# Two-layer network with gated recurrence, neighbourhood attention, dense FFN and MoE

A Trainium2 kernel in Tile, and a series of changes to it. Each change is traced through the code, then its result is given.

The kernel runs two layers over 256 context and 256 latent tokens: `mixer` (gated recurrence and attention), then a dense `ffn` after layer 0, and routing with an eight-expert `moe` after layer 1. Most weights arrive through `load` into `raw` tiles, are split into rounded `hi` and remainder `lo` parts by the Activation and Vector engines, and are multiplied in three passes by `mm3` into PSUM banks. Most activations live in 36 slots of the tag `t2k`, which a tile takes at its first write and returns after its last access. Generators such as `proj`, `proj_v` and `glu` interleave the work in code order. Tracked accesses to each tile order the engines, and `issue_after` adds order on one engine.

## The inputs

The reference program's inputs, by name, type and shape:

~~~text
x: float32 [1, 256, 1024]
c: float32 [1, 1024]
ctx: float32 [1, 256, 1024]
c_ctx: float32 [1024]
ada_w: float32 [2, 1024, 6144]
ada_b: float32 [2, 6144]
mix_norm_g: float32 [2, 1024]
ffn_norm_g: float32 [2, 1024]
w_in: float32 [2, 1024, 2560]
w_out: float32 [2, 1024, 1024]
na_rpb: float32 [2, 8, 15, 31]
conv_w: float32 [2, 4, 512]
conv_b: float32 [2, 512]
lru_wa: float32 [2, 2, 8, 64, 64]
lru_ba: float32 [2, 2, 512]
lru_wx: float32 [2, 2, 8, 64, 64]
lru_bx: float32 [2, 2, 512]
lru_lam: float32 [2, 2, 512]
ffn_w1: float32 [1, 1024, 3584]
ffn_w3: float32 [1, 1024, 3584]
ffn_w2: float32 [1, 3584, 1024]
moe_router: float32 [1, 1024, 8]
moe_router_b: float32 [1, 8]
moe_w1: float32 [1, 8, 1024, 3584]
moe_w3: float32 [1, 8, 1024, 3584]
moe_w2: float32 [1, 8, 3584, 1024]
final_g: float32 [1024]
~~~

## The kernel

This version passes the check below. Parts that the changes do not touch are left out, as marked.

~~~python
from contextlib import ExitStack
import numpy as np
import concourse.bass as bass
import concourse.tile as tile
from concourse import mybir
F32 = mybir.dt.float32
F32R = mybir.dt.float32r
I32 = mybir.dt.int32
U32 = mybir.dt.uint32
AF = mybir.ActivationFunctionType
ALU = mybir.AluOpType
AX = mybir.AxisListType
PSUM = bass.MemoryType.PSUM
P = 128
D = 1024
ND = D // P
NCTX = 256
NLAT = 256
T = NCTX + NLAT
DEPTH = 2
HEADS = 8
HD = 64
GW = 64
KH, KW = 8, 16
ROWS = NLAT // GW
LRU = 512
NLT = LRU // P
FF = 3584
NF = FF // P
NG = 4
GF = NF // NG
NE = 8
SLOTS = 128
EPS = 1e-6
NEG = -1e30
S_C = 0
S_ADAB = S_C + ND * 2
S_MG = S_ADAB + DEPTH * 6 * ND
S_FG = S_MG + DEPTH * ND
S_LRU = S_FG + DEPTH * ND
NLP = 11
S_RT = S_LRU + DEPTH * NLT * NLP
S_N = S_RT + ND * 32
K_ID = 0
K_UT = K_ID + P
K_IO = K_UT + P
K_MASK = K_IO + P
K_SEL = K_MASK + GW
K_S8 = K_SEL + 4
K_S2 = K_S8 + NE
K_N = K_S2 + 2
def constants():
# ... lines 53 to 60 left out
    k[:, K_MASK:K_MASK + GW] = np.tile(np.where(ok, 0.0, NEG), (2, 1))
# ... lines 62 to 70 left out
def layout(i):
# ... lines 72 to 75 left out
    o["hT0"] = con(tok.reshape(T, ND, P).transpose(1, 2, 0))
    pt = lambda v: v.reshape(-1, P).T
    cols = [np.stack([pt(f["c_ctx"]), pt(f["c"][0])], -1).reshape(P, -1)]
    cols.append(pt(f["ada_b"]))
# ... lines 80 to 98 left out
    o["w_out"] = con(f["w_out"].reshape(DEPTH, ND, P, 4, 2, P).transpose(0, 3, 2, 4, 1, 5)).reshape(DEPTH, 4, P, 2048)
    lw = np.zeros((DEPTH, P, NLT, 2, 2, P), np.float32)
    for g, n in enumerate(("lru_wa", "lru_wx")):
        w = f[n].reshape(DEPTH, 2, NLT, 2, HD, HD).transpose(0, 3, 4, 1, 2, 5)
        for s in range(2):
            lw[:, s * HD:(s + 1) * HD, :, :, g, s * HD:(s + 1) * HD] = w[:, s].transpose(0, 1, 3, 2, 4)
    o["lruw"] = lw.reshape(DEPTH, P, 2048)
    r2, c, s, k = np.meshgrid(np.arange(2), np.arange(GW), np.arange(6), np.arange(GW), indexing="ij")
    dr = s - 2 - r2 + KH - 1
    dc = np.clip(k - c, -(KW - 1), KW - 1) + KW - 1
    b = f["na_rpb"][:, :, dr.reshape(P, 6, GW), dc.reshape(P, 6, GW)]
    o["bias"] = con(b.transpose(0, 2, 1, 3, 4)).reshape(DEPTH, P, HEADS * 6 * GW)
    up = np.stack([f["ffn_w1"][0], f["ffn_w3"][0]])
    o["ffn_up"] = con(up.reshape(2, ND, P, NF, P).transpose(3, 2, 0, 1, 4)).reshape(NF, P, 2048)
    o["ffn_dn"] = con(f["ffn_w2"][0].reshape(NG, GF, P, 4, 2, P).transpose(0, 3, 2, 4, 1, 5)).reshape(NG, 4, P, GF * 256)
    up = np.stack([f["moe_w1"][0], f["moe_w3"][0]], 1)
    o["moe_up"] = con(up.reshape(NE, 2, 2, 4, P, 7, 512).transpose(0, 5, 1, 2, 4, 3, 6)).reshape(NE, 28, P, 2048)
    o["moe_dn"] = con(f["moe_w2"][0].reshape(NE, 14, 2, P, D).transpose(0, 1, 3, 2, 4)).reshape(NE, 14, P, 2048)
    o["rows"] = con(np.stack([f["ada_b"][1, 5 * D:], f["final_g"]]))
    o["rb"] = con(f["moe_router_b"])
    o["consts"] = constants()
    return o
RAW, RAW2, BASE, KEEP, NHI = 6, 5, 36, 8, 4
LAG = 2
WARM = 18
SILU = 0
NH2 = 0
HEAT = (6, 4, 8)
F0, F1, F2, F3, F4 = 0, (2, 4), 16, (0, 4), (4, 4, 4)
JS = ((0, (5,), 0), (1, (1, 0, 2, 4, 3), 0), (1, (5,), 0))
EARLY = 4
AT = 0
PRE = 1
US = 2
FILL = (1.0, 2.0)
BANKS = {"acc": 3, "S": 3, "T": 2}
def chain(*gs):
    for g in gs:
        yield from g
class Trunk:
    def __init__(self, ctx, tc, a, out, dump=None):
        self.tc, self.nc, self.a, self.out, self.ctx = tc, tc.nc, a, out, ctx
        self.dump = dump or (lambda *_: None)
        self.n = self.nload = self.nhalf = 0
        self.late = None
        self.hn = [[None, None], [None, None]]
        self.total = [[None, None], [None, None]]
    def nm(self, s):
        self.n += 1
        return f"{s}{self.n}"
    def load(self, src, n=2048):
        if self.late is not None:
            self.nload += 1
        if self.late is not None and (self.nload - 1) % (RAW + RAW2) >= RAW:
            t = self.late.tile([P, 2048], F32, tag="raw2", name=self.nm("raw"), bufs=RAW2)
        else:
            t = self.wpool.tile([P, 2048], F32, tag="raw", name=self.nm("raw"), bufs=RAW)
        self.nc.sync.dma_start(t[:, :n], src)
        return t
    def early(self, src):
        ts = [self.t2k(nm="early") for _ in range(4)]
        for i, t in enumerate(ts):
            self.nc.sync.dma_start(t, src[:, i * 512:(i + 1) * 512])
        return ts
    def split_early(self, ts):
        out, self.his = [], []
        for i in range(2):
            hi, lo = self.pair()
            for j in range(2):
                r, c = ts[i * 2 + j], slice(j * 512, (j + 1) * 512)
                a = self.nc.scalar.activation(hi[:, c], r, AF.Copy)
                self.nc.vector.tensor_sub(lo[:, c], r, hi[:, c])
            self.his.append(a)
            out.append((hi, lo))
        return out
    def split_chunk(self, src, n=2048):
        if isinstance(src, list):
            return self.split_early(src)
        return self.split_raw(self.load(src, n), n)
    def pair(self):
        pool, tag, n = self.wpool, "", NHI
        if self.late is not None:
            self.nhalf += 1
            if (self.nhalf - 1) % (NHI + NH2) >= NHI:
                pool, tag, n = self.late, "2", NH2
        return [pool.tile([P, 1024], F32R, tag=t + tag, name=self.nm(t), bufs=n) for t in ("hi", "lo")]
    def split_hi(self, raw, n):
        m = n // 2
        out, self.his = [], []
        for i in range(2):
            hi, lo = self.pair()
            self.his.append(self.nc.scalar.activation(hi[:, :m], raw[:, i * m:(i + 1) * m], AF.Copy))
            out.append((hi, lo))
        return out
    def split_lo(self, out, raw, n):
        m = n // 2
        for i, (hi, lo) in enumerate(out):
            self.nc.vector.tensor_sub(lo[:, :m], raw[:, i * m:(i + 1) * m], hi[:, :m])
    def split_half(self, raw, i):
        hi, lo = self.pair()
        r = raw[:, i * 1024:(i + 1) * 1024]
        self.nc.scalar.activation(hi, r, AF.Copy)
        self.nc.vector.tensor_sub(lo, r, hi)
        return hi, lo
    def split_raw(self, raw, n):
        out = self.split_hi(raw, n)
        self.split_lo(out, raw, n)
        return out
    def bank(self, tag="acc"):
        return self.psum.tile([P, 512], F32, tag=tag, name=self.nm("ps"), bufs=BANKS[tag])
    def t2k(self, dt=F32, nm="t"):
        return self.base.tile([P, 512], dt, tag="t2k", name=self.nm(nm), bufs=BASE)
    def mm3(self, out, l, r, start, stop):
        mm = self.nc.tensor.matmul
        mm(out, lhsT=l[0], rhs=r[0], start=start, stop=False)
        mm(out, lhsT=l[0], rhs=r[1], start=False, stop=False)
        mm(out, lhsT=l[1], rhs=r[0], start=False, stop=stop)
    def split_act(self, src, n=512):
        hi, lo = self.t2k(F32R, "ah"), self.t2k(F32R, "al")
        self.nc.scalar.activation(hi[:, :n], src, AF.Copy)
        self.nc.vector.tensor_sub(lo[:, :n], src, hi[:, :n])
        return hi, lo
    def setup(self):
        nc, tc, a, ctx = self.nc, self.tc, self.a, self.ctx
        cp = self.cp
        self.small = cp.tile([P, S_N], F32, name="small")
        nc.sync.dma_start(self.small[:, :S_LRU], a["small"][:, :S_LRU])
        self.k = cp.tile([P, K_N], F32, name="k")
# ... lines 227 to 229 left out
        for d in range(ND):
            t = self.top.tile([P, T], F32, name=f"hT{d}")
# ... lines 232 to 235 left out
        self.ones = cp.tile([P, P], F32, name="ones")
# ... lines 237 to 240 left out
        self.epst = cp.tile([P, 1], F32, name="epst")
        nc.vector.memset(self.epst, EPS)
        self.sT = self.top.tile([P, ND, 32], F32, name="sT")
        nc.gpsimd.memset(self.sT, 0.0)
        nc.scalar.activation(self.sT[:, :, 0:2], self.small[:, S_C:S_C + 2 * ND].rearrange("p (d s) -> p d s", s=2), AF.Silu)
        self.ada = [cp.tile([P, 6, ND, 2], F32, name=f"ada{l}") for l in range(DEPTH)]
        self.gs = [cp.tile([P, 2, ND, 2], F32, name=f"gs{l}") for l in range(DEPTH)]
        self.adab = self.small[:, S_ADAB:S_MG].rearrange("p (l j d) -> p l j d", l=DEPTH, j=6)
        self.lp = self.small[:, S_LRU:S_LRU + DEPTH * NLT * NLP].rearrange("p (l t n) -> p l t n", l=DEPTH, n=NLP)
        self.g2row = cp.tile([P, D], F32, name="g2row")
    def preload(self, f, after):
        self.nc.scalar.activation(self.stat.tile([P, 4], F32, tag="mx", name=self.nm("mx"))[0:1, 0:1], after, f)
    def lru_par(self):
        nc, cp = self.nc, self.cp
        lp = self.lp
        v = nc.vector
        lam = lp[:, :, :, 9:11]
        shp = [P, DEPTH, NLT, 2]
        t = [cp.tile(shp, F32, name=f"lam{i}") for i in range(5)]
        v.scalar_tensor_tensor(t[0], lam, -1.0, lam, ALU.mult, ALU.max)
        nc.scalar.activation(t[1], t[0], AF.Exp, scale=-1.0)
        v.tensor_scalar(t[2], t[1], 2.0, None, ALU.add)
        v.reciprocal(t[2], t[2])
        v.tensor_mul(t[1], t[1], t[2])
        v.tensor_mul(t[2], t[1], t[1])
        v.tensor_scalar(t[3], t[2], 1.0 / 13, 1.0 / 11, ALU.mult, ALU.add)
        for c in (9, 7, 5, 3, 1):
            v.tensor_mul(t[3], t[3], t[2])
            v.tensor_scalar(t[3], t[3], 1.0 / c, None, ALU.add)
        v.tensor_mul(t[3], t[3], t[1])
        v.tensor_scalar(t[4], lam, -1.0, 0.0, ALU.mult, ALU.max)
        v.scalar_tensor_tensor(t[4], t[3], 2.0, t[4], ALU.mult, ALU.add)
        self.sp4 = cp.tile(shp, F32, name="sp4")
        self.sp4n = cp.tile(shp, F32, name="sp4n")
        v.tensor_scalar(self.sp4, t[4], 4.0, None, ALU.mult)
        v.tensor_scalar(self.sp4n, t[4], -4.0, None, ALU.mult)
        self.hb = cp.tile([P, DEPTH, NLT, 4], F32, name="hb")
        v.tensor_scalar(self.hb, lp[:, :, :, 5:9], 0.5, None, ALU.mult)
    def fast_ada(self):
        nc = self.nc
        t = self.t2k(F32R, "sr")[:, :ND * 32].rearrange("p (d s) -> p d s", s=32)
        nc.vector.tensor_copy(t, self.sT)
        nc.vector.tensor_sub(t[:, :, 2:4], self.sT[:, :, 0:2], t[:, :, 0:2])
        return t
# ... lines 285 to 346 left out
    def start(self, rs):
        more = lambda ds: [self.load(self.a["adaw"][0, d // 4, d % 4]) for d in ds]
        raws = [self.load(self.a["w_in"][0, 6])]
        self.adaf += more(range(1, 2))
        raws.append(self.load(self.a["w_in"][0, 7]))
        self.adaf += more(range(2, ND))
        self.nc.sync.dma_start(self.small[:, S_LRU:], self.a["small"][:, S_LRU:])
        ps = [self.bank(("acc", "S")[i // 2]) for i in range(4)]
        at = []
        self.ada_first(0)
        m = self.scaled(0, 0, 0, rs, 0)
        halves = self.split_hi(raws[0], 2048)
        at.append(self.mod1(0, 0, 0, 0, m))
        self.split_lo(halves, raws[0], 2048)
        for d in range(ND):
            w = slice(d * P, (d + 1) * P)
            if d + 1 < ND:
                self.ada_first(d + 1)
                m = self.scaled(0, 0, 0, rs, d + 1)
            for i, p in enumerate(ps):
                if len(halves) == i:
                    halves += self.split_raw(raws[1], 2048)
                hi, lo = halves[i]
                self.mm3(p, (hi[:, w], lo[:, w]), at[d], d == 0, d == ND - 1)
            if d + 1 < ND:
                at.append(self.mod1(0, 0, 0, d + 1, m))
        return at, ps
    def g2_rows(self, rows):
        nc = self.nc
        nc.sync.dma_start(self.g2row, self.a["rows"][0].partition_broadcast(P))
        for n in range(2):
            pb = self.bank("S")
            nc.tensor.matmul(pb, lhsT=self.sel[:, n * 2 + 1:n * 2 + 2].to_broadcast([P, P]), rhs=rows, start=True, stop=True)
            g = self.g2row[:, n * 512:(n + 1) * 512]
            nc.vector.tensor_tensor(g, pb, g, ALU.add)
    def stat_add(self, d, t0):
        nc = self.nc
        n = T - t0
        if d == 0:
            self.part = self.bank("T")
        sq = self.t2k(nm="sq")
        a = nc.scalar.activation(sq[:, :n], self.hT[d][:, t0:], AF.Square)
        if d == 0:
            with self.tc.issue_after(a.ins):
                self.preload(AF.Abs_reciprocal_sqrt, self.epst[0:1, 0:1])
        g = 32 * (d % 4)
        nc.tensor.matmul(self.part[g:g + 32, :n], lhsT=self.ones[:, :32], rhs=sq[:, :n], start=d < 4, stop=d >= 4, tile_position=(0, g))
# ... lines 394 to 409 left out
    def scaled(self, l, which, t0, rs, d):
        m = self.t2k(nm="xn")
        for s in range(t0 // NCTX, 2):
            c = slice(s * NCTX - t0, (s + 1) * NCTX - t0)
            self.nc.vector.scalar_tensor_tensor(m[:, c], self.hT[d][:, s * NCTX:(s + 1) * NCTX], self.gs[l][:, which, d, s:s + 1],
                                                rs[:, c], ALU.mult, ALU.mult)
        return m
    def mod1(self, l, which, t0, d, m, split=True):
        nc = self.nc
        hi = self.t2k(F32R if split else F32, "ah")
        cs = [(s, slice(s * NCTX - t0, (s + 1) * NCTX - t0)) for s in range(t0 // NCTX, 2)]
        sh = self.ada[l][:, 3 * which, d]
        for s, c in cs:
            nc.scalar.activation(hi[:, c], m[:, c], AF.Identity, bias=sh[:, s:s + 1])
        if not split:
            return hi
# ... lines 426 to 429 left out
    def modulate(self, l, which, t0, rs, split=True):
        outs = []
        nxt = self.scaled(l, which, t0, rs, 0)
        for d in range(ND):
            m = nxt
            if d + 1 < ND:
                nxt = self.scaled(l, which, t0, rs, d + 1)
            outs.append(self.mod1(l, which, t0, d, m, split))
        return outs
    def resid(self, l, g, d, src, t0):
        for s in range(t0 // NCTX, 2):
            h = self.hT[d][:, s * NCTX:(s + 1) * NCTX]
            self.nc.vector.scalar_tensor_tensor(h, src[:, s * NCTX - t0:(s + 1) * NCTX - t0], self.ada[l][:, g, d, s:s + 1], h,
                                                ALU.mult, ALU.add)
    def first(self, halves, at, n, t0, evac):
        ps = [self.bank() for _ in halves]
        for k in range(ND):
            w = slice(k * P, (k + 1) * P)
            for p, (hi, lo) in zip(ps, halves):
                self.mm3(p[:, :n], (hi[:, w], lo[:, w]), (at[k][0][:, t0:t0 + n], at[k][1][:, t0:t0 + n]), k == 0, k == ND - 1)
        for i, p in enumerate(ps):
            evac(i, p[:, :n])
    def proj(self, l, mc, at, t0s, evacs, idx):
        for (hi, lo), t0, evac, i in zip(self.split_chunk(self.a["w_in"][l, mc]), t0s, evacs, idx):
            ps, n = self.bank(), T - t0
            for k in range(ND):
                w = slice(k * P, (k + 1) * P)
                self.mm3(ps[:, :n], (hi[:, w], lo[:, w]), (at[k][0][:, t0:], at[k][1][:, t0:]), k == 0, k == ND - 1)
                if k % 2:
                    yield
            evac(i, ps[:, :n])
    def proj_v(self, l, mc, at, vt):
        ch = self.split_chunk(self.a["w_in"][l, mc])
        for tt in range(4):
            ps = self.bank()
            for k in range(ND):
                hi, lo = ch[k // 4]
                w = slice(k % 4 * 256, (k % 4 + 1) * 256)
                t = slice(tt * P, (tt + 1) * P)
                self.mm3(ps[:, :256], (at[k][0][:, t], at[k][1][:, t]), (hi[:, w], lo[:, w]), k == 0, k == ND - 1)
                if k % 4 == 3:
                    yield
            self.nc.scalar.activation(vt[tt][:, (mc % 2) * 256:(mc % 2) * 256 + 256], ps[:, :256], AF.Copy)
    def conv(self, l, t, ps):
        nc = self.nc
        par = lambda i: self.lp[:, l, t, i:i + 1]
        pv = ps.rearrange("p (s c) -> p s c", s=2)
        u = self.t2k(nm="u")
        uv = u.rearrange("p (s c) -> p s c", s=2)
        nc.scalar.activation(u, ps, AF.Identity, scale=par(1), bias=par(4))
        for j, (o, i) in ((0, (slice(1, None), slice(0, NCTX - 1))), (2, (slice(0, NCTX - 1), slice(1, None))),
                          (3, (slice(0, NCTX - 2), slice(2, None)))):
            nc.vector.scalar_tensor_tensor(uv[:, :, o], pv[:, :, i], par(j), uv[:, :, o], ALU.mult, ALU.add)
        return u
    def gates(self, l, t, u, lw, u2=None):
        nc = self.nc
        st = []
        us = u2 or self.split_act(u)
        for d in range(2):
            th = []
            for g in range(2):
                ps = self.bank("S")
                o = slice((t % 2 * 4 + d * 2 + g) * P, (t % 2 * 4 + d * 2 + g + 1) * P)
                self.mm3(ps, (lw[0][:, o], lw[1][:, o]), us, True, True)
                x = self.t2k(nm="th")
                nc.scalar.activation(x, ps, AF.Tanh, scale=0.5, bias=self.hb[:, l, t, g * 2 + d:g * 2 + d + 1])
                th.append(x)
            a_, q = self.t2k(nm="a"), self.t2k(nm="q")
            sp, spn = self.sp4[:, l, t, d:d + 1], self.sp4n[:, l, t, d:d + 1]
            nc.scalar.activation(a_, th[0], AF.Exp, scale=spn, bias=spn)
            nc.scalar.activation(q, th[0], AF.Tanh, scale=sp, bias=sp)
            m = q
            nc.gpsimd.tensor_mul(th[0], a_, a_)
            nc.vector.scalar_tensor_tensor(m, th[0], 1.0, q, ALU.add, ALU.mult)
            iu = th[1]
            nc.vector.scalar_tensor_tensor(iu, th[1], 1.0, u, ALU.add, ALU.mult)
            st.append((t, d, a_, m, iu))
        return st
    def scan(self, st, ys):
        nc = self.nc
        for t, d, a_, m, iu in st:
            nc.scalar.activation(m, m, AF.Sqrt, scale=0.25)
        for t, d, a_, m, iu in st:
            nc.vector.tensor_mul(iu, iu, m)
            if d == 0:
                y = self.t2k(nm="yf")
                nc.vector.tensor_tensor_scan(y, a_, iu, 0.0, ALU.mult, ALU.add)
                ys[t] = y
            else:
                yb = self.t2k(nm="yb")
                nc.vector.tensor_tensor_scan(yb[:, NCTX - 1::-1], a_[:, NCTX - 1::-1], iu[:, NCTX - 1::-1], 0.0, ALU.mult, ALU.add)
                nc.vector.tensor_tensor_scan(yb[:, :NCTX - 1:-1], a_[:, :NCTX - 1:-1], iu[:, :NCTX - 1:-1], yb[:, 0:1], ALU.mult, ALU.add)
                nc.vector.tensor_add(ys[t], ys[t], yb)
    def attn(self, l, t0, q, k, v, bias, mix, fill):
        nc = self.nc
        n = T - t0
        units = [(ht, qt, hh) for ht in range(HEADS // 2) for qt in range(t0 // P, 4) for hh in range(2)]
        sm, po = {}, {}
        def scores(u):
            ht, qt, hh = u
            h = ht * 2 + hh
            r = slice(hh * HD, (hh + 1) * HD)
            lat = qt >= 2
            w = 4 * P if lat else 2 * P
            S = self.bank("S")
            self.mm3(S[:, :w], [x[r, qt * P - t0:(qt + 1) * P - t0] for x in q[ht]], [x[r, :w] for x in k[ht]], True, True)
            mx = self.stat.tile([P, 4], F32, tag="mx", name=self.nm("mx"))
            nc.vector.tensor_reduce(mx[:, 0:1], S[:, :NCTX], AX.X, ALU.min)
            if lat:
                b0 = (2 - 2 * (qt - 2)) * GW
                nc.vector.tensor_tensor_reduce(S[:, NCTX:], S[:, NCTX:], bias[h][:, b0:b0 + NLAT], 1.0, mx[:, 0:1],
                                               ALU.add, ALU.min, mx[:, 1:2])
            p = self.t2k(nm="p")
            nc.scalar.activation(p[:, :w], S[:, :w], AF.Exp, bias=mx[:, 1:2] if lat else mx[:, 0:1], scale=-1.0,
                                 accum_out=mx[:, 2:3])
            nc.vector.reciprocal(mx[:, 3:4], mx[:, 2:3])
            nc.vector.tensor_scalar(p[:, :w], p[:, :w], mx[:, 3:4], None, ALU.mult)
            sm[u] = p
        def turn(u):
            w = 4 * P if u[1] >= 2 else 2 * P
            p = sm[u]
            tp = self.bank("T")
            for i in range(0, w, P):
                nc.tensor.transpose(tp[:, i:i + P], p[:, i:i + P], self.ident)
            pt = self.t2k(nm="pt")
            nc.scalar.activation(pt[:, :w], tp[:, :w], AF.Copy)
            sm[u] = pt
        def weigh(ua, ub):
            ht, qt, _ = ua
            if ht not in po:
                po[ht] = self.bank("acc")
            nk = 4 if qt >= 2 else 2
            for kt in range(nk):
                for hh, u in enumerate((ua, ub)):
# ... lines 564 to 571 left out
        for i in range(m + LAG + 4):
# ... lines 573 to 579 left out
            j -= 2
            if j >= 0 and j % 2 and j < m:
                weigh(units[j - 1], units[j])
            credit += FILL[l]
# ... lines 584 to 586 left out
    def mixer(self, l, filler):
        nc = self.nc
        t0 = 0 if l == 0 else NCTX
        n = T - t0
        if l:
            filler(F3[0])
        rs = self.stat_end(0)
        if l:
            filler(F3[1])
        us, u2 = [None] * NLT, [None] * NLT
        def ev_x(t, ps):
            us[t] = self.conv(l, t, ps)
            u2[t] = self.split_act(us[t]) if t >= US else None
        kT, qT, ys = [None] * 4, [None] * 4, [None] * NLT
        def ev_k(t, ps):
            kT[t] = [self.top.tile([P, 512], F32R, tag="k", name=self.nm(x), bufs=4) for x in ("kh", "kl")]
            nc.scalar.activation(kT[t][0], ps, AF.Copy)
            nc.vector.tensor_sub(kT[t][1], ps, kT[t][0])
        def ev_q(t, ps):
            qT[t] = [self.t2k(F32R, nm=x)[:, :n] for x in ("qh", "ql")]
            nc.scalar.activation(qT[t][0], ps, AF.Copy, scale=-(HD ** -0.5))
            nc.vector.scalar_tensor_tensor(qT[t][1], ps, -(HD ** -0.5), qT[t][0], ALU.mult, ALU.subtract)
        def qk(t):
            return self.proj(l, t, at, (t0, 0), (ev_q, ev_k), (t, t))
        def run(g):
            for _ in g:
                pass
        if l == 0:
            at, ps = self.start(rs)
            gk = qk(0)
            next(gk)
            for t in range(NLT):
                ev_x(t, ps[t])
            self.lru_par()
        else:
            at = self.modulate(l, 0, 0, rs)
            self.first(self.split_chunk(self.a["w_in"][l, 6]), at, T, 0, ev_x)
            run(self.proj(l, 7, at, (0, 0), (ev_x, ev_x), (2, 3)))
            gk = qk(0)
        lw = self.load(self.a["lruw"][l])
        run(gk)
        filler(F4[0])
        lh = self.split_half(lw, 0)
        st = self.gates(l, 0, us[0], lh, u2[0]) + self.gates(l, 1, us[1], lh, u2[1])
        run(qk(1))
        vt = [self.top.tile([P, 512], F32, tag="v", name=self.nm("v"), bufs=4) for _ in range(4)]
        gv = self.proj_v(l, 4, at, vt)
        next(gv)
        self.scan(st, ys)
        filler(F4[1])
        lh = self.split_half(lw, 1)
        st = self.gates(l, 2, us[2], lh, u2[2]) + self.gates(l, 3, us[3], lh, u2[3])
        run(gv)
        mix = [None] * ND
        def ev_g(t, ps):
            g = self.t2k(nm="g")
            nc.scalar.activation(g[:, :n], ps, AF.Gelu_apprx_tanh)
            nc.vector.tensor_mul(g[:, :n], g[:, :n], ys[t][:, t0:])
            mix[4 + t] = self.split_act(g[:, :n], n)
        fl = chain(self.proj_v(l, 5, at, vt), qk(2), qk(3), *(self.proj(l, 8 + i, at, (t0, t0), (ev_g, ev_g), (2 * i, 2 * i + 1)) for i in range(2)))
        if PRE:
            next(fl)
        self.scan(st, ys)
        filler(F4[2])
        mk = self.k[:, None, K_MASK:K_MASK + GW].to_broadcast([P, 6, GW])
        bs = []
        for h in range(HEADS):
            b = self.top.tile([P, 6 * GW], F32, tag="bias", name=self.nm("bias"), bufs=4)
            nc.sync.dma_start(b[:, :6 * GW], self.a["bias"][l, :, h * 6 * GW:(h + 1) * 6 * GW])
            bv = b[:, :6 * GW].rearrange("p (s c) -> p s c", c=GW)
            nc.vector.scalar_tensor_tensor(bv, bv, -1.0, mk, ALU.mult, ALU.subtract)
            bs.append(b)
        self.attn(l, t0, qT, kT, vt, bs, mix, lambda: next(fl, None))
        run(fl)
        for c in range(4):
            if l == DEPTH - 1 and c == AT:
                self.ahead = [self.early(self.a["moe_up"][0, RAW + i]) for i in range(EARLY)]
            for m, (hi, lo) in enumerate(self.split_chunk(self.a["w_out"][l, c])):
                ps = self.bank()
                for k in range(ND):
                    w = slice(k * P, (k + 1) * P)
                    self.mm3(ps[:, :n], (hi[:, w], lo[:, w]), (mix[k][0][:, :n], mix[k][1][:, :n]), k == 0, k == ND - 1)
                self.resid(l, 2, c * 2 + m, ps, t0)
                self.stat_add(c * 2 + m, t0)
            if l == 0:
                filler(1)
            if l == DEPTH - 1 and c == 2:
                self.turn_h(0)
    def ffn(self, filler):
        nc = self.nc
        filler(F1[0])
        rs = self.stat_end(0)
        self.sr = self.fast_ada()
        filler(F1[1])
        a2 = self.modulate(0, 1, 0, rs)
        for g in range(NG):
            gt = []
            def glu(h1, h3):
                s = self.top.tile([P, 512], F32, tag="k", name=self.nm("s"), bufs=4)
                nc.scalar.activation(s, h1, AF.Silu)
                nc.vector.tensor_mul(s, s, h3)
                gt.append(self.split_act(s))
            for f in range(GF):
                src = self.a["ffn_up"][g * GF + f]
                h = []
                if g == 0 and f == 0:
                    self.first(self.split_chunk(src), a2, T, 0, lambda i, ps: h.append(ps))
                    glu(*h)
                else:
                    for i, (hi, lo) in enumerate(self.split_chunk(src)):
                        ps = self.bank(("acc", "S")[i])
                        for k in range(ND):
# ... lines 699 to 702 left out
                if 1 <= g * GF + f <= F0 or NF - 2 - F2 <= g * GF + f < NF - 2:
                    filler(1)
            for c in range(4):
                for m, (hi, lo) in enumerate(self.split_chunk(self.a["ffn_dn"][g, c], GF * 256)):
# ... lines 707 to 713 left out
    def heat(self, n, after):
        hot = self.hot
        with self.tc.issue_after(after.ins):
            for _ in range(n):
                after = self.nc.tensor.matmul(hot[:, :2 * P], lhsT=self.ur[:, :P], rhs=self.ur[:, :2 * P], start=True, stop=True)
        return after
    def route(self, filler):
# ... lines 721 to 726 left out
        rs = self.stat_end(NCTX, AF.Silu)
        filler(24)
        self.hot = self.bank("acc")
        self.heat(HEAT[0], self.turn_h(1))
        a2 = self.modulate(1, 1, NCTX, rs, split=False)
        rt = self.small[:, S_RT:S_RT + ND * 32].rearrange("p (d e) -> p d e", e=32)
        rb = mp.tile([P, NE], F32, name="rb")
# ... lines 734 to 736 left out
        self.msk = mp.tile([P, 2, NE], F32, name="msk")
        mr = mp.tile([P, 2, NE], F32R, name="mskr")
        self.gate = mp.tile([P, 2, NE], F32, name="gate")
        self.rank = mp.tile([P, 2, NE], F32, name="rank")
        io8 = self.k[:, None, K_IO:K_IO + NE].to_broadcast([P, 2, NE])
        wide = lambda x: x.to_broadcast([P, 2, NE])
        pq = self.bank("T")
        for d in range(ND):
# ... lines 745 to 749 left out
        lg = mp.tile([P, 2, NE], F32, name="lg")
        mx = mp.tile([P, 2, 8], F32, name="mx8")
        ix = mp.tile([P, 2, 8], U32, name="ix8")
        fi = mp.tile([P, 2, 8], F32, name="fi8")
        w = mp.tile([P, 2, 4], F32, name="wt")
        m1 = mp.tile([P, 2, NE], F32, name="m1")
        m2 = mp.tile([P, 2, NE], F32, name="m2")
# ... lines 757 to 778 left out
        def turn_x(hf):
            for t in range(2):
                tp = self.bank((("acc", "acc"), ("S", "T"))[hf][t])
                for i in range(4):
                    nc.tensor.transpose(tp[:, i * P:(i + 1) * P], a2[hf * 4 + i][:, t * P:(t + 1) * P], self.ident)
                nc.scalar.activation(self.Xh[t][hf], tp, AF.Copy)
                with tc.issue_after(last.ins):
                    last2 = v.tensor_sub(self.Xl[t][hf], tp, self.Xh[t][hf])
            return last2
# ... lines 788 to 799 left out
        self.rank2 = mp.tile([P, 2, NE], F32, name="rank2")
        self.cnt = mp.tile([P, NE], F32, name="cnt")
        v.tensor_copy(self.cnt, pr[:, 2 * NE:3 * NE])
    def overflow(self):
        v, mp = self.nc.vector, self.cp
        v.tensor_scalar(self.rank2, self.rank, -float(SLOTS), None, ALU.add)
        big = mp.tile([P, NE + 1], F32, name="bigc")
        v.tensor_scalar(big[:, :NE], self.cnt, float(SLOTS), None, ALU.is_gt)
        v.tensor_reduce(big[:, NE:], big[:, :NE], AX.X, ALU.add)
        self.nover = mp.tile([P, 1], I32, name="nover")
        v.tensor_copy(self.nover, big[:, NE:])
    def turn_h(self, hf):
        nc = self.nc
        for t in range(2):
            tp = self.bank("T")
            for i in range(4):
                last = nc.tensor.transpose(tp[:, i * P:(i + 1) * P], self.hT[hf * 4 + i][:, NCTX + t * P:NCTX + (t + 1) * P], self.ident)
            self.hn[t][hf] = self.t2k(nm="hn")
            nc.scalar.activation(self.hn[t][hf], tp, AF.Copy)
        return last
    def cols(self, e):
        return [[x[:, t, e:e + 1] for t in range(2)] for x in (self.msk, self.gate, self.rank)]
    def one_hot(self, msk, rank):
        iot = self.k[:, K_IO:K_IO + P]
        oh = []
        for t in range(2):
            o = self.cp.tile([P, SLOTS], F32R, tag="oh", name=self.nm("oh"), bufs=2)
            last = self.nc.vector.tensor_scalar(o, iot, rank[t], msk[t], ALU.is_equal, ALU.mult)
            oh.append(o)
        return oh, last
    def gather(self, msk, gate, rank, oh=None):
        nc = self.nc
        if oh is None:
            oh, _ = self.one_hot(msk, rank)
        xe = [[], []]
        for hf in range(2):
            for xs, X in zip(xe, (self.Xh, self.Xl)):
                ps = self.bank("S")
                for i in range(4):
                    for t in range(2):
                        nc.tensor.matmul(ps[:, i * P:(i + 1) * P], lhsT=X[t][hf][:, i * P:(i + 1) * P], rhs=oh[t], start=t == 0, stop=t == 1)
                x = self.t2k(F32R, "xe")
                nc.scalar.activation(x, ps, AF.Copy)
                xs += [x[:, i * P:(i + 1) * P] for i in range(4)]
        return list(zip(*xe))
    def slots(self, msk, gate, rank):
        nc, cp = self.nc, self.cp
        gt = cp.tile([P, 2 * P], F32, tag="gt", name=self.nm("gt"), bufs=1)
# ... lines 848 to 854 left out
        gs = cp.tile([P, 1], F32, tag="gslot", name=self.nm("gslot"), bufs=2)
        nc.scalar.activation(gt, tp[:, :2 * P], AF.Copy, accum_out=gs)
        oht = cp.tile([P, 2 * P], F32R, tag="oht", name=self.nm("oht"), bufs=2)
        nc.vector.tensor_scalar(oht, gt, 0.0, None, ALU.is_gt)
        return oht, gs
    def expert_up(self, src, xe, mid=iter(())):
        nc = self.nc
        gt, tail = [], None
        def glu(s, h):
            nc.vector.tensor_mul(s, s, h)
            yield
            tp = self.bank("S")
            for i in range(4):
                nc.tensor.transpose(tp[:, i * P:(i + 1) * P], s[:, i * P:(i + 1) * P], self.ident)
            yield
            a, b = self.split_act(tp)
            gt.extend((a[:, i * P:(i + 1) * P], b[:, i * P:(i + 1) * P]) for i in range(4))
            yield
        for fc in range(7):
            s = self.sbuf[fc % 2]
            for j in range(2):
                ps = self.bank(("acc", "S")[j])
                for kc in range(2):
                    ch = self.split_chunk(src(fc * 4 + j * 2 + kc))
                    if tail and j == 0:
                        next(tail)
                    if j == 1 and kc == 1:
                        with self.tc.issue_after(self.his[SILU].ins):
                            nc.scalar.activation(s, h, AF.Silu)
                    for kk in range(4):
                        k = kc * 4 + kk
                        hi, lo = ch[kk // 2]
                        w = slice(kk % 2 * 512, (kk % 2 + 1) * 512)
                        self.mm3(ps, xe[k], (hi[:, w], lo[:, w]), k == 0, k == ND - 1)
                    if j == 0 and kc == 0:
                        if tail:
                            next(tail)
                    next(mid, None)
                h = ps if j == 0 else h
            tail = glu(s, ps)
        return gt, tail
    def expert_down(self, src, up, cols, last=False):
        gt, tail = up
        py = [self.bank("T"), self.bank("T")]
        for c in range(14):
            if last and 4 <= c < 8:
                t, hf = divmod(c - 4, 2)
                self.total[t][hf] = ps = self.bank(("acc", "acc", "acc", "S")[c - 4])
                self.nc.tensor.matmul(ps, lhsT=self.ident, rhs=self.hn[t][hf], start=True, stop=False)
            ch = self.split_chunk(self.early(src(c)) if last and c == 13 else src(c))
            if c < 2:
                next(tail)
            for ff, hf in ((0, 0), (0, 1), (1, 0), (1, 1)):
                f, w, (hi, lo) = c * 2 + ff, slice(hf * 512, hf * 512 + 512), ch[ff]
                self.mm3(py[hf], gt[f], (hi[:, w], lo[:, w]), f == 0, f == NF - 1)
            if c == 0:
                next(tail)
            if c == 2:
                slot = self.slots(*cols)
        return py, slot
    def scatter(self, py, slot, last=False):
        nc = self.nc
        ys = []
        for hf in range(2):
            nc.vector.scalar_tensor_tensor(py[hf], py[hf], slot[1][:, 0:1], self.g2row[:, hf * 512:(hf + 1) * 512], ALU.mult, ALU.mult)
            yield
        for hf in range(2):
            ys.append(self.split_act(py[hf]))
            yield
        for t in range(2):
            for hf in range(2):
                ps = self.total[t][hf] if last else self.bank("acc")
                for i in range(2):
                    nc.tensor.matmul(ps, lhsT=slot[0][:, t * P:(t + 1) * P], rhs=ys[hf][i], start=i == 0 and not last, stop=i == 1)
                h = self.hn[t][hf]
                if not last:
                    nc.vector.tensor_add(h, h, ps)
                yield
    def moe(self):
        nxt, prev = self.gather(*self.cols(0), self.oh0), iter(())
        self.overflow()
        for e in range(NE):
            up = self.expert_up(lambda c: self.ahead[c - RAW] if e == 0 and RAW <= c < RAW + EARLY else self.a["moe_up"][e, c], nxt, prev)
            if e + 1 < NE:
                nxt = self.gather(*self.cols(e + 1))
            last = e == NE - 1
            prev = self.scatter(*self.expert_down(lambda c: self.a["moe_dn"][e, c], up, self.cols(e), last), last)
        self.fg = self.wpool.tile([P, 2048], F32, tag="raw", name="fg", bufs=RAW)
        nc = self.nc
        nc.sync.dma_start(self.fg[:, :D], self.a["rows"][1].partition_broadcast(P))
        self.o = self.wpool.tile([P, 2048], F32, tag="raw", name="o", bufs=RAW)
        self.st = self.cp.tile([P, 2, 6], F32, name="st")
        for _ in prev:
            pass
        with self.tc.issue_after(self.his[-1].ins):
            nc.scalar.activation(self.st[0:1, 0, 0:1], self.ones[0:1, 0:1], AF.Sqrt)
        self.final(self.total)
        for t in range(2):
            for hf in range(2):
                nc.scalar.activation(self.hn[t][hf], self.total[t][hf], AF.Copy)
        self.rest()
    def rest(self):
        tc, nc, cp, v = self.tc, self.nc, self.cp, self.nc.vector
        n = nc.values_load(self.nover[0:1, 0:1], min_val=0, max_val=2 * NLAT // (SLOTS + 1))
        with tc.For_i(0, n, 1):
            mx = cp.tile([P, 8], F32, name="omx")
            ix = cp.tile([P, 8], U32, name="oix")
            fi = cp.tile([P, 8], F32, name="ofi")
            ei = cp.tile([P, 1], I32, name="oei")
            sel = cp.tile([P, NE], F32, name="osel")
            keep = cp.tile([P, NE], F32, name="okeep")
# ... lines 966 to 973 left out
            for nm, x in (("om", self.msk), ("og_", self.gate), ("or", self.rank2)):
                t = cp.tile([P, 2, NE], F32, name=nm)
                r = cp.tile([P, 2, 1], F32, name=nm + "r")
# ... lines 977 to 979 left out
            e = nc.values_load(ei[0:1, 0:1], engines=[mybir.EngineType.SP], min_val=0, max_val=NE - 1)
            src = lambda w: lambda c: self.a[w][bass.ds(e, 1), c].rearrange("o p n -> (o p) n")
            up = self.expert_up(src("moe_up"), self.gather(*cols))
            for _ in self.scatter(*self.expert_down(src("moe_dn"), up, cols)):
                pass
            self.final(self.hn)
    def final(self, h):
        nc, cp, v = self.nc, self.cp, self.nc.vector
        st = self.st
        o = [[self.o[:, (t * 2 + hf) * 512:(t * 2 + hf + 1) * 512] for hf in range(2)] for t in range(2)]
        def square(t, hf):
            nc.scalar.activation(o[t][hf], h[t][hf], AF.Square, accum_out=st[:, t, hf:hf + 1])
        def root(t):
            v.tensor_add(st[:, t, 2:3], st[:, t, 0:1], st[:, t, 1:2])
            v.tensor_scalar(st[:, t, 3:4], st[:, t, 2:3], 1.0 / D, EPS, ALU.mult, ALU.add)
            nc.scalar.activation(st[:, t, 4:5], st[:, t, 3:4], AF.Sqrt)
            v.reciprocal(st[:, t, 5:6], st[:, t, 4:5])
        def store(t):
            for hf in range(2):
                v.scalar_tensor_tensor(o[t][hf], h[t][hf], st[:, t, 5:6], self.fg[:, hf * 512:(hf + 1) * 512], ALU.mult, ALU.mult)
                (nc.sync, nc.scalar)[hf].dma_start(self.out[t * P:(t + 1) * P, hf * 512:(hf + 1) * 512], o[t][hf])
        square(0, 0)
# ... lines 1002 to 1008 left out
    def build(self):
        tc, ctx = self.tc, self.ctx
        self.cp = ctx.enter_context(tc.tile_pool(name="const", bufs=1))
        self.psum = ctx.enter_context(tc.tile_pool(name="psum", bufs=1, space=PSUM))
        self.wpool = ctx.enter_context(tc.tile_pool(name="w", bufs=2))
        self.base = ctx.enter_context(tc.tile_pool(name="base", bufs=1))
        steps = {}
        def filler(n):
            for _ in range(n):
                next(steps["it"], None)
        with tc.tile_pool(name="top", bufs=1) as self.top, tc.tile_pool(name="stat", bufs=4) as self.stat:
            self.setup()
            steps["it"] = self.ada_steps(0, (2, 4, 3))
            for d in range(ND):
                self.stat_add(d, 0)
            self.mixer(0, filler)
            filler(24)
            self.dump("h1", self.hT)
            steps["it"] = chain(*(self.ada_steps(l, js, fast) for l, js, fast in JS))
            self.ffn(filler)
            self.dump("h2", self.hT)
            self.mixer(1, filler)
            self.dump("h3", self.hT)
            self.route(filler)
        self.late = ctx.enter_context(tc.tile_pool(name="late", bufs=1))
        self.sbuf = [self.t2k(nm="s") for _ in range(2)]
        self.moe()
_INS = ["hT0", "small", "consts", "adaw", "w_in", "w_out", "lruw", "bias", "ffn_up", "ffn_dn", "moe_up", "moe_dn", "rows", "rb"]
def kernel(**inputs):
# ... lines 1038 to 1042 left out
    for name in _INS:
        arrays[f"in_{name}_dram"] = lay[name]
        a[name] = nc.dram_tensor(f"in_{name}_dram", lay[name].shape, mybir.dt.from_np(lay[name].dtype), kind="ExternalInput").ap()
    out = nc.dram_tensor("out_0_dram", (NLAT, D), F32, kind="ExternalOutput").ap()
# ... lines 1047 to 1051 left out
~~~

## The check

Each version is built for the chip and then run in the instruction-level simulator with its race detector on. The run must end, and the outputs must be finite and agree with the reference within bounds. A version can fail by a data race (a PSUM bank conflict among them), a semaphore race, a deadlock, NaN or inf, wrong values, a read of memory that it has not written, or a refusal by the build. The simulator fills memory that was never written with NaN and refuses most reads of bytes that still belong to an earlier tile. Tile gives a tile its slot at its first write; tiles of one tag take their slots in the order in which the code first writes them, while other ready work may be reordered; a deadlock over slots is found when the kernel is built.

## Change 1, to the kernel above

~~~diff
--- before.py
+++ after.py
@@ -127,9 +127,10 @@
 F0, F1, F2, F3, F4 = 0, (2, 4), 16, (0, 4), (4, 4, 4)
 JS = ((0, (5,), 0), (1, (1, 0, 2, 4, 3), 0), (1, (5,), 0))
 EARLY = 4
-AT = 0
+AT = 1
+AGAIN = (15, 16)
 PRE = 1
-US = 2
+US = 4
 FILL = (1.0, 2.0)
 BANKS = {"acc": 3, "S": 3, "T": 2}
 def chain(*gs):
~~~

The change sets `AT` to 1 and `US` to 4, so the early `moe_up` loads are issued one `w_out` chunk later and `ev_x` no longer splits any `us[t]`, and it adds a constant `AGAIN`. Two things are to be checked: whether `gates` gets a valid split of every `us[t]` when `u2[t]` is `None`, and whether the `t2k` slots suffice in the new order of first writes.

`NLT` is 512 // 128 = 4, so `t >= US` is false for `t` 0 to 3 and every `u2[t]` is `None`. `gates` begins with `us = u2 or self.split_act(u)`, so each call makes its own pair: Activation copies `u` into `hi`, Vector writes `u - hi` into `lo`, and `mm3` reads both. `us[t]` stays live to the `iu` line of the same call. Each split is valid.

In both layers the gates are fullest at the last `q` of `gates(l, 3, ...)`: `at` 16 tiles, `us[3]` 1, `qT[0]` and `qT[1]` 4, `ys` 2, nine from three finished directions, and `th[0]`, `th[1]`, `a_`, `q`. That makes 36 of `BASE` = 36, because the pair of `us[3]` goes back after the fourth `mm3`, which needs no `t2k` slot.

In the `w_out` loop of layer 1, `mix` holds at most 16 tiles, the early loads from `c == 1` hold 16, and `turn_h(0)` adds 2. That is 34; `sq` needs one at a time, and its matmul releases it.

Verdict: it passes the check.

Result: the version passed the check.

## Change 2, to the kernel above

~~~diff
--- before.py
+++ after.py
@@ -611,24 +611,35 @@
         def run(g):
             for _ in g:
                 pass
+        def gated(i):
+            lh = self.split_half(lw, i)
+            return [x for t in (2 * i, 2 * i + 1) for x in self.gates(l, t, us[t], lh, u2[t])]
         if l == 0:
             at, ps = self.start(rs)
-            gk = qk(0)
-            next(gk)
+            lw = self.load(self.a["lruw"][l])
+            early = qk(0)
+            next(early)
             for t in range(NLT):
                 ev_x(t, ps[t])
             self.lru_par()
+            todo = [qk(1)]
         else:
+            lw = self.load(self.a["lruw"][l])
             at = self.modulate(l, 0, 0, rs)
             self.first(self.split_chunk(self.a["w_in"][l, 6]), at, T, 0, ev_x)
-            run(self.proj(l, 7, at, (0, 0), (ev_x, ev_x), (2, 3)))
-            gk = qk(0)
-        lw = self.load(self.a["lruw"][l])
-        run(gk)
+            early = self.proj(l, 7, at, (0, 0), (ev_x, ev_x), (2, 3))
+            next(early)
+            todo = [qk(0), qk(1)]
+        st = gated(0)
+        run(early)
         filler(F4[0])
-        lh = self.split_half(lw, 0)
-        st = self.gates(l, 0, us[0], lh, u2[0]) + self.gates(l, 1, us[1], lh, u2[1])
-        run(qk(1))
+        for g in todo[:-1]:
+            next(g)
+            run(g)
+        next(todo[-1])
+        self.scan(st, ys)
+        run(todo[-1])
+        filler(F4[1])
         vt = [self.top.tile([P, 512], F32, tag="v", name=self.nm("v"), bufs=4) for _ in range(4)]
         gv = self.proj_v(l, 4, at, vt)
         next(gv)
~~~

The change loads `lw` earlier, adds a helper `gated`, and places the first gates and a call of `scan` among the `qk` projections, ahead of the `vt` tiles. Two things are to be checked: whether the `raw` slot of `lw` can stay held until its second half is split, and whether `scan` runs exactly once on each list `st` over the whole of `mixer`.

`lw` takes one of the `RAW` = 6 slots, and `split_half(lw, 1)` is its last reader. The chunks of `qk(0)`, `qk(1)` and `proj_v` use the other five, and each goes back once split. That slot can stay held.

`scan(st, ys)` now stands before `run(todo[-1])`, and the old `self.scan(st, ys)` after `next(gv)` remains, with `st` still the list of `gated(0)`. So all its `a_`, `m` and `iu` stay live until the second call. After `run(early)` in layer 0, `t2k` holds `at` 16, `us[2]` and `us[3]` 2, their early splits 4, `st` 12 and `qT[0]` 2: all 36.

Any `t2k` tile of `filler(F4[0])` queues ahead of the first scan's `y`, and `y` alone would be the 37th. `m` is freed by the second scan's `tensor_mul`, which overwrites `iu` and so follows the first scan's read of it, the instruction that writes `y`. `a_` and `iu` go back later still. `at`, `us`, the early splits and `qT` wait for later projections, gates and attention, whose tiles queue behind. The circle closes. A second `Sqrt` and product would also spoil `ys`, but the build stops first.

Verdict: it deadlocks.

Result: the version deadlocked.

~~~text
DeadlockException: Deadlock detected!
Tile bias230_1178 (needed by I-1179, InstDMACopy from kernel.py::666) is waiting for a slot of tag 'bias' of pool 'top' (bufs=4); all of that tag's slots are held by bias226_1166, bias227_1169, bias228_1172, bias229_1175.
Tile rows142_742 (needed by I-743, InstActivation from kernel.py::311) is waiting for a slot of tag 't2k' of pool 'base' (bufs=36); all of that tag's slots are held by a110_598, a116_617, a124_640, a130_659, ah100_543, ah39_213, ah49_260, ah55_297, ah61_334, ah67_371, ah73_408, ah79_445, ah85_482, ah97_534, al101_544, al40_216, al50_263, al56_300, al62_337, al68_374, al74_411, al80_448, al86_485, al98_535, q111_599, q117_618, q125_641, q131_660, qh132_684, ql133_685, th109_596, th115_615, th123_638, th129_657, u96_529, u99_538.
[cut]
~~~

## Change 3, on top of change 1

~~~diff
--- before.py
+++ after.py
@@ -128,6 +128,7 @@
 JS = ((0, (5,), 0), (1, (1, 0, 2, 4, 3), 0), (1, (5,), 0))
 EARLY = 4
 AT = 1
+E0 = 2
 AGAIN = (15, 16)
 PRE = 1
 US = 4
@@ -498,7 +499,7 @@
             a_, q = self.t2k(nm="a"), self.t2k(nm="q")
             sp, spn = self.sp4[:, l, t, d:d + 1], self.sp4n[:, l, t, d:d + 1]
             nc.scalar.activation(a_, th[0], AF.Exp, scale=spn, bias=spn)
-            nc.scalar.activation(q, th[0], AF.Tanh, scale=sp, bias=sp)
+            self.lastq = nc.scalar.activation(q, th[0], AF.Tanh, scale=sp, bias=sp)
             m = q
             nc.gpsimd.tensor_mul(th[0], a_, a_)
             nc.vector.scalar_tensor_tensor(m, th[0], 1.0, q, ALU.add, ALU.mult)
@@ -508,8 +509,9 @@
         return st
     def scan(self, st, ys):
         nc = self.nc
-        for t, d, a_, m, iu in st:
-            nc.scalar.activation(m, m, AF.Sqrt, scale=0.25)
+        with self.tc.issue_after(self.lastq.ins):
+            for t, d, a_, m, iu in st:
+                nc.scalar.activation(m, m, AF.Sqrt, scale=0.25)
         for t, d, a_, m, iu in st:
             nc.vector.tensor_mul(iu, iu, m)
             if d == 0:
@@ -612,31 +614,39 @@
         def run(g):
             for _ in g:
                 pass
+        def gated(i):
+            lh = self.split_half(lw, i)
+            return [x for t in (2 * i, 2 * i + 1) for x in self.gates(l, t, us[t], lh, u2[t])]
         if l == 0:
             at, ps = self.start(rs)
-            gk = qk(0)
-            next(gk)
+            lw = self.load(self.a["lruw"][l])
+            early = qk(0)
+            next(early)
             for t in range(NLT):
                 ev_x(t, ps[t])
             self.lru_par()
+            todo = [qk(1)]
         else:
+            lw = self.load(self.a["lruw"][l])
             at = self.modulate(l, 0, 0, rs)
             self.first(self.split_chunk(self.a["w_in"][l, 6]), at, T, 0, ev_x)
-            run(self.proj(l, 7, at, (0, 0), (ev_x, ev_x), (2, 3)))
-            gk = qk(0)
-        lw = self.load(self.a["lruw"][l])
-        run(gk)
+            early = self.proj(l, 7, at, (0, 0), (ev_x, ev_x), (2, 3))
+            next(early)
+            todo = [qk(0), qk(1)]
+        st = gated(0)
+        run(early)
         filler(F4[0])
-        lh = self.split_half(lw, 0)
-        st = self.gates(l, 0, us[0], lh, u2[0]) + self.gates(l, 1, us[1], lh, u2[1])
-        run(qk(1))
+        for g in todo[:-1]:
+            next(g)
+            run(g)
+        next(todo[-1])
+        self.scan(st, ys)
+        run(todo[-1])
+        filler(F4[1])
         vt = [self.top.tile([P, 512], F32, tag="v", name=self.nm("v"), bufs=4) for _ in range(4)]
         gv = self.proj_v(l, 4, at, vt)
         next(gv)
-        self.scan(st, ys)
-        filler(F4[1])
-        lh = self.split_half(lw, 1)
-        st = self.gates(l, 2, us[2], lh, u2[2]) + self.gates(l, 3, us[3], lh, u2[3])
+        st = gated(1)
         run(gv)
         mix = [None] * ND
         def ev_g(t, ps):
@@ -661,7 +671,7 @@
         run(fl)
         for c in range(4):
             if l == DEPTH - 1 and c == AT:
-                self.ahead = [self.early(self.a["moe_up"][0, RAW + i]) for i in range(EARLY)]
+                self.ahead = [self.early(self.a["moe_up"][0, E0 + i]) for i in range(EARLY)]
             for m, (hi, lo) in enumerate(self.split_chunk(self.a["w_out"][l, c])):
                 ps = self.bank()
                 for k in range(ND):
@@ -934,8 +944,14 @@
     def moe(self):
         nxt, prev = self.gather(*self.cols(0), self.oh0), iter(())
         self.overflow()
+        def src(e, c):
+            if e == 0 and E0 <= c < E0 + EARLY:
+                return self.ahead[c - E0]
+            if e == 0 and c in AGAIN:
+                return self.early(self.a["moe_up"][0, c])
+            return self.a["moe_up"][e, c]
         for e in range(NE):
-            up = self.expert_up(lambda c: self.ahead[c - RAW] if e == 0 and RAW <= c < RAW + EARLY else self.a["moe_up"][e, c], nxt, prev)
+            up = self.expert_up(lambda c: src(e, c), nxt, prev)
             if e + 1 < NE:
                 nxt = self.gather(*self.cols(e + 1))
             last = e == NE - 1
~~~

The change reorders gates, scans and projections in `mixer`, queues the `Sqrt` activations behind `lastq`, and takes expert 0's early chunks from `E0`, with the `AGAIN` chunks loaded through `early`. Two things are to be checked: whether the `t2k` slots suffice for the tiles of `ahead` and `AGAIN` beside those still live, and whether `lastq` always precedes the `Sqrt` activations without closing a cycle of waits.

`mixer` fills `ahead[i]` from chunk `E0 + i`, and `src` returns `ahead[c - E0]` for `c` 2 to 5, so index and chunk agree. Expert 0 opens with at most `hn` 4, `sbuf` 2, `xe` 4 and `ahead` 16 tiles: 26, or 34 with the eight `Xh` and `Xl` blocks counted in the same tag. `split_early` returns the 16 at chunks 2 to 5. At chunk 16 both `AGAIN` chunks hold 8 tiles beside those ten and three `gt` pairs: 24, or 32. `BASE` is 36, so the slots suffice.

`gates` sets `self.lastq` at each `Tanh` into `q`, and each `scan` follows its `gated` call, so the edge leads from a `Sqrt` back to an earlier activation. A circle would need that last `q` to wait for a slot that only a `Sqrt` frees. In `gated(0)` of layer 0 it meets `at` 16, `us` 3, nine finished tiles and its own four: 32. In `gated(1)` it meets `at` 16, `us[3]` 1, `qT` 4, `ys` 2, nine and four: 36. A slot exists in both.

Verdict: it passes the check.

Result: the version passed the check.

## Change 4, on top of change 3

~~~diff
--- before.py
+++ after.py
@@ -127,9 +127,7 @@
 F0, F1, F2, F3, F4 = 0, (2, 4), 16, (0, 4), (4, 4, 4)
 JS = ((0, (5,), 0), (1, (1, 0, 2, 4, 3), 0), (1, (5,), 0))
 EARLY = 4
-AT = 1
-E0 = 2
-AGAIN = (15, 16)
+AT = 0
 PRE = 1
 US = 4
 FILL = (1.0, 2.0)
@@ -671,7 +669,7 @@
         run(fl)
         for c in range(4):
             if l == DEPTH - 1 and c == AT:
-                self.ahead = [self.early(self.a["moe_up"][0, E0 + i]) for i in range(EARLY)]
+                self.ahead = [self.early(self.a["moe_up"][0, RAW + i]) for i in range(EARLY)]
             for m, (hi, lo) in enumerate(self.split_chunk(self.a["w_out"][l, c])):
                 ps = self.bank()
                 for k in range(ND):
@@ -944,14 +942,8 @@
     def moe(self):
         nxt, prev = self.gather(*self.cols(0), self.oh0), iter(())
         self.overflow()
-        def src(e, c):
-            if e == 0 and E0 <= c < E0 + EARLY:
-                return self.ahead[c - E0]
-            if e == 0 and c in AGAIN:
-                return self.early(self.a["moe_up"][0, c])
-            return self.a["moe_up"][e, c]
         for e in range(NE):
-            up = self.expert_up(lambda c: src(e, c), nxt, prev)
+            up = self.expert_up(lambda c: self.ahead[c - RAW] if e == 0 and RAW <= c < RAW + EARLY else self.a["moe_up"][e, c], nxt, prev)
             if e + 1 < NE:
                 nxt = self.gather(*self.cols(e + 1))
             last = e == NE - 1
~~~

The change sets `AT` back to 0, removes `E0`, `AGAIN` and the helper `src` in `moe`, and numbers the early chunks from `RAW` at load and at use. Two things are to be checked: whether every chunk that `expert_up` takes from `ahead` is the one loaded there, and whether the `t2k` slots suffice when `early` runs before the first `w_out` chunk.

`mixer` fills `ahead[i]` with `self.a["moe_up"][0, RAW + i]`, chunks 6 to 9. For `e == 0` and `RAW <= c < RAW + EARLY` the lambda returns `self.ahead[c - RAW]`, so chunk 6 meets `ahead[0]` and chunk 9 meets `ahead[3]`. Every other chunk is loaded from `moe_up[e, c]`. `split_early` puts the four 512-column pieces in the order of a whole chunk. Each chunk is the one asked for.

With `AT` 0 the 16 early DMAs stand in the code ahead of the first `w_out` load. `mix` holds at most 16 tiles, so 32 of 36 slots cover both, and no early tile waits for a `mix` slot that a later `w_out` chunk frees. `turn_h(0)` makes 34, which leaves room for `sq`.

In expert 0, `hn` 4, `sbuf` 2, `xe` 4, `ahead` 16 and the first `gt` pair at chunk 5 come to at most 28, or 36 with the eight `Xh` and `Xl` blocks. The next pair is written at chunk 9, after the splits of chunks 6 to 8 return 12 slots.

Verdict: it passes the check.

Result: the version passed the check.

## Change 5, on top of change 3

~~~diff
--- before.py
+++ after.py
@@ -671,7 +671,7 @@
         run(fl)
         for c in range(4):
             if l == DEPTH - 1 and c == AT:
-                self.ahead = [self.early(self.a["moe_up"][0, E0 + i]) for i in range(EARLY)]
+                self.ahead = [self.early(self.a["moe_up"][0, RAW + i]) for i in range(EARLY)]
             for m, (hi, lo) in enumerate(self.split_chunk(self.a["w_out"][l, c])):
                 ps = self.bank()
                 for k in range(ND):
~~~

The change makes `mixer` load the early `moe_up` chunks of expert 0 from index `RAW + i` in place of `E0 + i`, and leaves `src` in `moe` as it was. Two things are to be checked: whether `ahead[c - E0]` holds chunk `c` of `moe_up` for each `c` that `src` serves from it, and whether the `t2k` tiles of `ahead` are released before later tiles need their slots.

`mixer` now writes `ahead[0]` to `ahead[3]` from `moe_up[0, 6]` to `moe_up[0, 9]`, since `RAW` is 6. `src` still tests `E0 <= c < E0 + EARLY` with `E0` = 2 and returns `self.ahead[c - E0]`, so chunk `c` from 2 to 5 is served with the weights of chunk `c + 4`.

`expert_up` numbers its chunks `fc * 4 + j * 2 + kc`. Chunks 2 and 3 are the `j` = 1 weights of `fc` 0 and receive those of `fc` 1; chunks 4 and 5 are the `j` = 0 weights of `fc` 1 and receive those of `fc` 2. All are `[P, 2048]` and fully written, so the build and the memory rules have nothing to refuse. The product `s * h` in blocks 0 and 1 of seven mixes weights of different columns, for every token that fills one of the `SLOTS` of expert 0.

The tiles of `ahead` are still read by `split_early` at chunks 2 to 5. Beside `hn` 4, `sbuf` 2 and `xe` 4 they make at most 26, or 34 with `Xh` and `Xl`, so slots suffice. The finite outputs are wrong.

Verdict: it gives wrong values.

Result: the version gave wrong values.

~~~text
output 0 (1, 256, 1024): relative error 6.471e-02 (under 2e-2 is asked for); farthest at (0, 177, 460): 1.225443720817566 for -0.8428035974502563
~~~

## Change 6, on top of change 3

~~~diff
--- before.py
+++ after.py
@@ -509,9 +509,8 @@
         return st
     def scan(self, st, ys):
         nc = self.nc
-        with self.tc.issue_after(self.lastq.ins):
-            for t, d, a_, m, iu in st:
-                nc.scalar.activation(m, m, AF.Sqrt, scale=0.25)
+        for t, d, a_, m, iu in st:
+            nc.scalar.activation(m, m, AF.Sqrt, scale=0.25)
         for t, d, a_, m, iu in st:
             nc.vector.tensor_mul(iu, iu, m)
             if d == 0:
~~~

The change removes the `issue_after` block around the `Sqrt` activations in `scan`, so no edge to `lastq` orders them any longer. Two things are to be checked: whether each `Sqrt` on `m` is still ordered after the Vector write of `m` and before its use, and whether the results stay right if the scheduler moves a `Sqrt` among the `Tanh` and `Exp` activations of `gates`.

`m` is the tile `q`. Activation writes it by `Tanh`, Vector overwrites it with `(th[0] + 1) * q`, `activation(m, m, AF.Sqrt, scale=0.25)` reads and rewrites it, and `tensor_mul(iu, iu, m)` reads the root. Each step reads what the one before wrote in the same tile, so tracked accesses order Vector write, `Sqrt` and product across the two engines. The removed block only ordered `Sqrt` against other activations. The chain of `m` holds without it.

Once its own `m` is written, a `Sqrt` may now stand between a `Tanh` and an `Exp` of a later direction. Those work on other tiles, and each activation computes from its own operands. The functions may need different tables; the Trainium skill's page "ScalarE: Activation LUTs" states that a compiler pass puts a load before every activation that needs one, about 2.7 µs per switch. Such a move costs time and changes no value.

Dropping an edge adds no wait either: `m` can go back to `t2k` sooner, and the order of first writes in that tag is still the code's.

Verdict: it passes the check.

Result: the version passed the check.

## Change 7, on top of change 3

~~~diff
--- before.py
+++ after.py
@@ -944,14 +944,8 @@
     def moe(self):
         nxt, prev = self.gather(*self.cols(0), self.oh0), iter(())
         self.overflow()
-        def src(e, c):
-            if e == 0 and E0 <= c < E0 + EARLY:
-                return self.ahead[c - E0]
-            if e == 0 and c in AGAIN:
-                return self.early(self.a["moe_up"][0, c])
-            return self.a["moe_up"][e, c]
         for e in range(NE):
-            up = self.expert_up(lambda c: src(e, c), nxt, prev)
+            up = self.expert_up(lambda c: self.ahead[c - RAW] if e == 0 and RAW <= c < RAW + EARLY else self.a["moe_up"][e, c], nxt, prev)
             if e + 1 < NE:
                 nxt = self.gather(*self.cols(e + 1))
             last = e == NE - 1
~~~

The change removes the helper `src` from `moe` and lets expert 0 take chunks `RAW` to `RAW + EARLY - 1` from `ahead` and all others from `moe_up`, while `mixer` is left alone. Two things are to be checked: whether `ahead[c - RAW]` holds chunk `c` of `moe_up`, and whether the `raw` and `raw2` slots serve chunks 15 and 16 now that `load` fetches them.

`mixer` still fills `ahead[i]` from `moe_up[0, E0 + i]` with `E0` = 2, so the four entries hold chunks 2 to 5. The new lambda takes `self.ahead[c - RAW]` for `c` 6 to 9, so chunk 6 gets chunk 2, 7 gets 3, 8 gets 4 and 9 gets 5. Chunks 2 to 5 themselves come correctly through `load`.

With the numbering `fc * 4 + j * 2 + kc`, the `j` = 1 half of `fc` 1 is computed with the weights of `fc` 0, and the `j` = 0 half of `fc` 2 with those of `fc` 1. Shapes agree and all bytes are written, so nothing is refused. Two of the seven hidden blocks are wrong for each token that fills one of the `SLOTS` of expert 0.

Chunks 0 to 5 are loads 1 to 6 into `raw`, chunks 10 to 14 are loads 7 to 11 into `raw2`, and chunks 15 and 16 are loads 12 and 13, again in `raw`. The earlier `raw` tiles go back once `split_raw` has read them, so the slots hold. Wrong weights alone decide, and the outputs deviate.

Verdict: it gives wrong values.

Result: the version gave wrong values.

~~~text
output 0 (1, 256, 1024): relative error 6.327e-02 (under 2e-2 is asked for); farthest at (0, 96, 460): -2.679645299911499 for -0.9957325458526611
~~~
